# A change to a kernel

A Trainium2 kernel in Tile. Each change is traced through the code before it is run; then its result is given, and at the end why.

## The inputs

From the reference program:

~~~python
D_MODEL = 2048
BATCH = 1
SEQ = 256
DEPTH = 2
GRID_W = 64
MIX_WIDTH = D_MODEL
HALF = MIX_WIDTH // 2
HEAD_DIM = 128
NA_HEADS = HALF // HEAD_DIM
NA_WIN_ROWS_MAX = 8
NA_WIN_COLS = 16
HG_HEADS = HALF // HEAD_DIM
HG_EXPAND = 128
HG_FDIM = HG_HEADS * HG_EXPAND
HG_VDIM = HALF // HG_HEADS
HG_CHUNK = 64
POOL_WINDOWS = (2, 4, 8, 16)
POOL_GROUPS = len(POOL_WINDOWS)
POOL_GROUP_DIM = HALF // POOL_GROUPS
GQA_Q_HEADS = HALF // HEAD_DIM
GQA_KV_HEADS = 2
KV_W = GQA_KV_HEADS * HEAD_DIM
Q_BLOCK = 128
ROPE_THETA = 10000.0
FFN_HIDDEN = -(-8 * D_MODEL // (3 * 256)) * 256
AB_IN = 3 * HALF + 2 * HG_FDIM + HG_FDIM + 2 * HALF
CD_IN = HALF + HALF + 2 * KV_W
N_AB = (DEPTH + 1) // 2
N_CD = DEPTH // 2
DN_ALPHA = (2 * DEPTH) ** 0.25
DN_BETA = (8 * DEPTH) ** -0.25
LN_EPS = 1e-5
RMS_EPS = 1e-6
kernel_name = "hybrid_natten_hgrn2_pool_gqa_encoder"
_drawn_inputs = setup_inputs
def setup_inputs(seed: int = 0) -> dict:
    key = jax.random.key(seed)
    ks = jax.random.split(key, 19)
    n = jax.random.normal
    f32 = jnp.float32
    return {
        "x": n(ks[0], (BATCH, SEQ, D_MODEL), f32),
        "ab_w_in": n(ks[1], (N_AB, D_MODEL, AB_IN), f32) * D_MODEL ** -0.5,
        "ab_w_out": n(ks[2], (N_AB, MIX_WIDTH, D_MODEL), f32) * (MIX_WIDTH ** -0.5 * DN_BETA),
        "na_rpb": 0.1 * n(ks[3], (N_AB, NA_HEADS, 2 * NA_WIN_ROWS_MAX - 1, 2 * NA_WIN_COLS - 1), f32),
        "hg_lb_logits": 0.5 * n(ks[4], (N_AB, HG_FDIM), f32),
        "hg_norm_w": 1.0 + 0.1 * n(ks[5], (N_AB, HALF), f32),
        "cd_w_in": n(ks[6], (N_CD, D_MODEL, CD_IN), f32) * D_MODEL ** -0.5,
        "cd_w_out": n(ks[7], (N_CD, MIX_WIDTH, D_MODEL), f32) * (MIX_WIDTH ** -0.5 * DN_BETA),
        "pool_w": n(ks[8], (N_CD, POOL_GROUPS, POOL_GROUP_DIM, POOL_GROUP_DIM), f32) * POOL_GROUP_DIM ** -0.5,
        "pool_scale": 1.0 + 0.1 * n(ks[9], (N_CD, HALF), f32),
        "d_q_norm": 1.0 + 0.1 * n(ks[10], (N_CD, HEAD_DIM), f32),
        "d_k_norm": 1.0 + 0.1 * n(ks[11], (N_CD, HEAD_DIM), f32),
        "ln_mix_g": 1.0 + 0.1 * n(ks[12], (DEPTH, D_MODEL), f32),
        "ln_mix_b": 0.02 * n(ks[13], (DEPTH, D_MODEL), f32),
        "ffn_w_gate": n(ks[14], (DEPTH, D_MODEL, FFN_HIDDEN), f32) * D_MODEL ** -0.5,
        "ffn_w_up": n(ks[15], (DEPTH, D_MODEL, FFN_HIDDEN), f32) * D_MODEL ** -0.5,
        "ffn_w_down": n(ks[16], (DEPTH, FFN_HIDDEN, D_MODEL), f32) * (FFN_HIDDEN ** -0.5 * DN_BETA),
        "ln_ffn_g": 1.0 + 0.1 * n(ks[17], (DEPTH, D_MODEL), f32),
        "ln_ffn_b": 0.02 * n(ks[18], (DEPTH, D_MODEL), f32),
    }
def setup_inputs(seed=0):
    import zlib
    import numpy as np
    out = dict(_drawn_inputs(seed))
    spreads = {}
    factors = {'na_rpb': 8.0, 'hg_norm_w': 3.546, 'd_q_norm': 8.0, 'd_k_norm': 8.0, 'pool_scale': 2.727}
    for name, (base, spread) in spreads.items():
        noise = np.random.default_rng([zlib.crc32(name.encode()), seed]).standard_normal(out[name].shape)
        drawn = base * np.exp(spread * noise) if base else spread * noise
        out[name] = __import__('jax').numpy.asarray(drawn.astype(out[name].dtype))
    for name, factor in factors.items():
        out[name] = (out[name] * factor).astype(out[name].dtype)
    return out
~~~

## The kernel

This version passes the check below. Parts that the changes do not touch are left out, as marked.

~~~python
import math
from contextlib import ExitStack
import numpy as np
import concourse.bass as bass
import concourse.tile as tile
from concourse import mybir
from concourse._compat import with_exitstack
from concourse.masks import make_identity
F32 = mybir.dt.float32
F32R = mybir.dt.float32r
I32 = mybir.dt.int32
AF = mybir.ActivationFunctionType
ALU = mybir.AluOpType
PSUM = bass.MemoryType.PSUM
P = 128
T = 256
NT = T // P
D = 2048
KT = D // P
NCH = 512
HEADS = 8
HID = 5632
NHC = HID // NCH
# ... lines 24 to 28 left out
ALPHA = 4.0 ** 0.25
# ... lines 30 to 33 left out
A_Q, A_K, A_V, H_Q, H_FF, H_FB, H_I, H_G = (8 * i for i in range(8))
def ab_plan():
    def chunk(kind, i):
        if kind in ("g", "v"):
            return [(H_G if kind == "g" else A_V) + 4 * i + a for a in range(4)]
        first, second = {"hgz": (H_FF, H_FB), "hgq": (H_Q, H_I), "qk": (A_Q, A_K)}[kind]
        return [first + 2 * i, first + 2 * i + 1, second + 2 * i, second + 2 * i + 1]
    return [((kind, i), chunk(kind, i)) for kind, i in AB_ORDER]
def cd_plan():
    return [
        ("kv", list(range(16, 20))),
        (("q", 0), list(range(8, 12))),
        (("q", 1), list(range(12, 16))),
        (("c", 0), list(range(0, 4))),
        (("c", 1), list(range(4, 8))),
    ]
AB_ORDER = (('hgz', 0), ('hgq', 0), ('hgz', 1), ('hgq', 1), ('g', 0), ('v', 0), ('qk', 0), ('qk', 1), ('hgz', 2), ('hgq', 2), ('hgz', 3), ('hgq', 3), ('v', 1), ('qk', 2), ('qk', 3), ('g', 1))
AB_OUT_GROUPS = (2, 0, 1, 3)
CD_OUT_GROUPS = (2, 0, 3, 1)
# ... lines 53 to 62 stand in the diff
    mult, add, sub = ALU.mult, ALU.add, ALU.subtract
    cp = ctx.enter_context(tc.tile_pool(name="cp", bufs=1))
    wp = ctx.enter_context(tc.tile_pool(name="wp", bufs=1))
    ap_ = ctx.enter_context(tc.tile_pool(name="acts", bufs=1))
    sm = ctx.enter_context(tc.tile_pool(name="sm", bufs=4))
    banks = {}
    def open_banks(kind):
        if banks:
# ... lines 71 to 90 stand in the diff
        return nc.tensor.transpose(o, src, eye)
    def split(hi, lo, src):
        nc.scalar.copy(hi, src)
        return nc.vector.tensor_tensor(lo, src, hi.bitcast(F32), op=sub).ins
    pending = []
    rings = [(wp, 4)]
    turn = [0]
    def open_ring(pool, bufs):
        rings.append((pool, bufs))
        turn[0] = -12
    ahead = []
    held = [0]
    last_load = [None]
    low = []
    first = [True]
    idle_work = []
    def load_half(src, between=()):
        behind = ahead if held[0] > 0 else ()
        held[0] -= 1
        slots = [r for r in rings for _ in range(r[1])]
        pool, bufs = rings[0] if turn[0] < 0 else slots[turn[0] * 3 % len(slots) if len(slots) % 3 else turn[0] % len(slots)]
        turn[0] += 1
        with tc.high_priority(offset=400):
            raw = wp.tile([P, 2, NCH], F32, tag="raw", name="raw", bufs=4)
            hi = pool.tile([P, 2, NCH], F32R, tag="whi", name="whi", bufs=bufs)
            lo = pool.tile([P, 2, NCH], F32R, tag="wlo", name="wlo", bufs=bufs)
            parts = 1 + len(between)
            n = 2 // parts
            for i in range(parts):
                if i:
                    between[i - 1]()
                s = slice(i * n, (i + 1) * n)
                load = nc.sync.dma_start(raw[:, s, :], src[:, s, :])
                if first[0]:
                    tc.keep_in_program_order(load)
                last_load[0] = load.ins
                with ExitStack() as order:
                    for ins in behind:
                        order.enter_context(tc.issue_after(ins))
                    low.append(split(hi[:, s, :], lo[:, s, :], raw[:, s, :]))
        return hi, lo
    def two(k):
        return k, k + 1
    later = []
    def half_done(n=1):
        for entry in list(later):
            entry[0] -= n
            if entry[0] <= 0:
                later.remove(entry)
                entry[1]()
    def mm_chunk(halves, lhs, outs, tok_major=False, after=None, before=None):
        n = len(halves)
        loaded = []
        def step():
            if next(pending[0], None) is None:
                pending.pop()
        def mms(i, tok, pin=False, kks=(0, 1)):
# ... lines 148 to 158 stand in the diff
            for tok in range(NT):
                for i in range(n):
                    if pending and i >= FIRST_STEP:
                        step()
                    mms(i, tok, True)
                    if pending and tok == 0:
                        held[0] = HELD
                while pending:
                    step()
# ... lines 168 to 174 stand in the diff
                        for work in idle_work[:2]:
                            work()
                    del idle_work[:2]
                for kks in ((0,), (1,)) if before and i == 0 else ((0, 1),):
                    for tok in range(NT):
                        mms(i, tok, kks=kks)
                half_done()
            if after:
                for tok in range(NT):
                    after(tok)
    def rstd_of(var, n, scale=None, eps=LN_EPS):
        r = sm.tile([P, 8], F32, tag="rstd", name="rstd", bufs=6)
        if scale is None:
            nc.vector.tensor_scalar(r[:, :n], var, eps, None, op0=add)
        else:
            nc.vector.tensor_scalar(r[:, :n], var, scale, eps, op0=mult, op1=add)
        nc.gpsimd.tensor_tensor(r[:, :n], r[:, :n], mhalf[:, :n], op=ALU.pow)
        return r
    def new_xT():
        xh = [ap_.tile([P, KT, P], F32R, tag=f"xTh{t}", name=f"xTh{t}") for t in range(NT)]
        xl = [ap_.tile([P, KT, P], F32R, tag=f"xTl{t}", name=f"xTl{t}") for t in range(NT)]
        return xh, xl
    def new_yT():
        yh = ap_.tile([P, 4, T], F32R, tag="yTh", name="yTh", bufs=4)
        yl = ap_.tile([P, 4, T], F32R, tag="yTl", name="yTl", bufs=4)
        return yh, yl
    def x_lhs(xT):
        return lambda tok, k: (xT[0][tok][:, k, :], xT[1][tok][:, k, :])
    def y_lhs(groups):
        def f(tok, k):
            g = groups[k // 4]
            s = slice(tok * P, (tok + 1) * P)
            return g[0][:, k % 4, s], g[1][:, k % 4, s]
        return f
    def transpose4(src, hi, lo, ahead_by=0):
        t = trp()
        for k in range(4):
            transpose(t[:, k * P : (k + 1) * P], src[:, k * P : (k + 1) * P], ident)
        v = t.rearrange("p (k t) -> p k t", k=4)
        with tc.high_priority(offset=ahead_by):
            return split(hi, lo, v)
    def split_tile(pool, shape, src, tag, bufs=1):
        hi = pool.tile(shape, F32R, tag=tag + "h", name=tag + "h", bufs=bufs)
        lo = pool.tile(shape, F32R, tag=tag + "l", name=tag + "l", bufs=bufs)
# ... lines 219 to 227 stand in the diff
        return pair[0][ix], pair[1][ix]
    def new_stats():
        return [sm.tile([P, 4, 6], F32, tag=f"st{t}", name=f"st{t}", bufs=1) for t in range(NT)]
    def residual_tools(res, gam, bet, betT, stats, defer=False):
        def evac(tok, n, psum, start, last):
            r = res[tok][:, n * NCH : (n + 1) * NCH]
            if start:
                nc.vector.scalar_tensor_tensor(r, r, ALPHA, psum, op0=mult, op1=add)
            else:
                nc.vector.tensor_tensor(r, r, psum, op=add)
            if last:
                nc.vector.bn_stats(stats[tok][:, n, :], r)
        def norm(tok, xT=None, out_rows=None):
            mv = sm.tile([P, 2], F32, tag="mv", name="mv", bufs=2)
            nc.vector.bn_aggr(mv, stats[tok])
            rstd = rstd_of(mv[:, 1:2], 1)
            def cols(j):
                s = slice(j * NCH, (j + 1) * NCH)
                return res[tok][:, s], gam[:, s], bet[:, s]
            def centre(j):
                r, g, _ = cols(j)
                return nc.vector.scalar_tensor_tensor(r, r, mv[:, 0:1], g, op0=sub, op1=mult)
            def scale(j):
                r, _, b = cols(j)
                return nc.vector.scalar_tensor_tensor(r, r, rstd[:, 0:1], b, op0=mult, op1=add)
            def store(j):
                nc.sync.dma_start(out_rows[tok * P : (tok + 1) * P, j * NCH : (j + 1) * NCH], cols(j)[0])
            if out_rows is None:
                for j in range(4):
                    dve = centre(j)
                for j in range(4):
                    r = cols(j)[0]
                    act = nc.scalar.activation(r, r, AF.Copy, scale=rstd[:, 0:1])
                ahead[:] = [dve.ins, act.ins]
                pending.append(flip(tok, xT))
            else:
                for j in (3, 0, 1):
                    tc.keep_in_program_order(centre(j))
                r, _, b = cols(3)
                nc.scalar.activation(r, r, AF.Copy, scale=rstd[:, 0:1])
                nc.gpsimd.tensor_tensor(r, r, b, op=add)
                for j in (0, 1, 2):
                    if j == 2:
                        tc.keep_in_program_order(centre(j))
                    tc.keep_in_program_order(scale(j))
                    store(j)
                store(3)
        def flip(tok, xT):
            for j in range(4):
                s = slice(j * NCH, (j + 1) * NCH)
                r = res[tok][:, s]
                with tc.high_priority(offset=1000):
                    t = mxp() if j % 2 else trp()
                    for k in range(4):
                        tc.keep_in_program_order(transpose(t[:, k * P : (k + 1) * P], r[:, k * P : (k + 1) * P], ident))
                    for part in range(2):
                        for k in range(4):
                            hi, lo = xT[0][tok][:, 4 * j + k, :], xT[1][tok][:, 4 * j + k, :]
                            tk, bk = t[:, k * P : (k + 1) * P], betT[:, 4 * j + k : 4 * j + k + 1]
                            if part == 0:
                                act = nc.scalar.activation(hi, tk, AF.Identity, bias=bk)
                            else:
                                dve = nc.vector.scalar_tensor_tensor(lo, tk, bk, hi.bitcast(F32), op0=add, op1=sub)
                if defer:
                    idle_work.append(lambda r=r, s=s: nc.vector.tensor_tensor(r, r, bet[:, s], op=add))
                else:
                    nc.gpsimd.tensor_tensor(r, r, bet[:, s], op=add)
                if j == 3:
                    ahead[:] = [dve.ins, act.ins]
                yield j
        return evac, norm
    def load_gb(pool, i, which):
        g = pool.tile([P, D], F32, tag="gam", name="gam", bufs=1)
        b = pool.tile([P, D], F32, tag="bet", name="bet", bufs=1)
        nc.sync.dma_start(g, a[f"ln_{which}_g"][i : i + 1, :].to_broadcast([P, D]))
        nc.sync.dma_start(b, a[f"ln_{which}_b"][i : i + 1, :].to_broadcast([P, D]))
        bT = pool.tile([P, 64], F32, tag="betT", name="betT", bufs=1)[:, :KT]
        nc.sync.dma_start(bT, a[f"ln_{which}_bT"][i])
        return g, b, bT
    def out_proj(w, order, groups, res, gb):
        evac, norm = residual_tools(res, *gb, new_stats(), True)
        lhs = y_lhs(groups)
        xT = new_xT()
        for n in range(4):
            outs = [acc() for _ in range(NT)]
            halves = [(w[n, 2 * g + i], two(4 * g + 2 * i)) for g in order for i in range(2)]
            def after(tok):
                with tc.high_priority(offset=1000 if n == 3 else 0):
                    evac(tok, n, outs[tok], True, True)
                    if n == 3:
                        norm(tok, xT)
            mm_chunk(halves, lhs, outs, tok_major=(n == 3), after=after)
# ... lines 320 to 326 stand in the diff
            s = slice(2 * SEVEN[0], 2 * SEVEN[0] + 2 * n)
            nc.vector.tensor_tensor(xs[:, t], xT[0][t][:, s, :].bitcast(F32), xT[1][t][:, s, :].bitcast(F32), op=add)
            yield
        x11, x12, x21, x22 = (xs[:, t, e : 2 * n : 2, :] for t in range(2) for e in range(2))
        e, f, g, h = (fs[:, i] for i in range(4))
        nc.vector.tensor_tensor(e, x22, x21, op=sub)
        nc.vector.tensor_tensor(f, e, x11, op=add)
        yield
        nc.vector.tensor_tensor(g, x11, x21, op=sub)
        nc.vector.tensor_tensor(h, x12, f, op=sub)
        yield
        hi, lo = split_tile(sp, [P, 4, n, P], fs, "fm")
        for i, p in enumerate(SEVEN):
# ... lines 340 to 408 stand in the diff
        def whole(c, first):
            gouts = [acc() for _ in range(NT)]
            sil = {}
            def silu(tok):
                if sps:
                    sil[tok] = sps[0].tile([P, NCH], F32, tag=f"g{tok}", name=f"g{tok}", bufs=1)
                else:
                    sil[tok] = mix_pool.tile([P, NCH], F32, tag="sil", name="sil", bufs=3)
                nc.scalar.activation(sil[tok], gouts[tok], AF.Silu)
            mm_chunk([(w[c, i][:, :2], (2 * i, 2 * i + 1)) for i in range(8)], lhs, gouts, tok_major=first, after=silu)
            uouts = [mxp() for _ in range(NT)]
            y = new_yT()
            def gated(tok):
# ... lines 422 to 432 stand in the diff
                    if next(making[0], "end") == "end":
                        return
            later.append([1, make])
        def change_rooms():
            close_mix()
# ... lines 438 to 486 stand in the diff
        for p in probs:
            t = trp().rearrange("p (k q) -> p k q", k=NT)
            for kt in range(NT):
                for qt in range(NT):
                    transpose(t[:, kt, qt * P : (qt + 1) * P], p[:, qt, kt * P : (kt + 1) * P], ident)
            pts.append(split_tile(pool, [P, NT, T], t, "pt", 2))
        o = mxp().rearrange("p (h q) -> p h q", h=2)
        for h, pt in enumerate(pts):
            for kt in range(NT):
                mm3(o[:, h, :], v_of(h, kt), at(pt, slice(None), kt), kt == 0, kt == NT - 1)
        return o
    def exp_rows(pool, src, nm):
        e = pool.tile([P, NT, T], F32, tag="e", name="e", bufs=2)
        z = sm.tile([P, NT], F32, tag="z", name="z")
        for qt in range(NT):
            nc.scalar.activation(e[:, qt, :], src[:, qt, :], AF.Exp, bias=nm[:, qt : qt + 1], accum_out=z[:, qt : qt + 1])
        rz = sm.tile([P, NT], F32, tag="rz", name="rz")
        nc.vector.reciprocal(rz, z)
        for qt in range(NT):
            nc.vector.tensor_scalar(e[:, qt, :], e[:, qt, :], rz[:, qt : qt + 1], None, op0=mult)
        return e
    def ab_mixer(mp, xT, yT):
        x0s = [None]
        def load_x(i):
# ... lines 511 to 515 left out
            s = slice(2 * i, 2 * i + n)
            r = slice(2 * i % 4, 2 * i % 4 + n)
            x0 = x0s[0]
            def part(tok):
                with tc.high_priority(offset=400):
                    tc.keep_in_program_order(nc.sync.dma_start(x0[:, tok, r], a["xT"][tok, :, s, :]))
                    split(xT[0][tok][:, s, :], xT[1][tok][:, s, :], x0[:, tok, r])
# ... lines 523 to 530 left out
        lg, ex, rs, lbp, lb, om = (sm.tile([P, HEADS], F32, name=n, bufs=1) for n in ("lg", "ex", "rs", "lbp", "lb", "om"))
        def constants_in():
            first[0] = False
            with tc.issue_after(last_load[0]):
# ... lines 535 to 538 left out
            nc.vector.tensor_tensor(ex, lg, lg, op=sub)
            nc.scalar.activation(ex, ex, AF.Exp)
            nc.vector.reciprocal(rs, ex)
            nc.vector.tensor_tensor(lbp, ex, rs, op=mult)
            nc.vector.tensor_tensor(lb, lbp, lbp, op=sub)
            nc.vector.tensor_scalar(om, lb, -1.0, 1.0, op0=mult, op1=add)
        lhs = x_lhs(xT)
        obn, hg, vn = {}, {}, {}
        def pair(tag, bufs=2):
            return mp.tile([P, 2, T], F32, tag=tag, name=tag, bufs=bufs)
        def nat(outs, scale=None):
            t = mp.tile([P, NT, NCH], F32, tag="nat", name="nat", bufs=2)
            for tok in range(NT):
                if scale is None:
                    nc.scalar.copy(t[:, tok, :], outs[tok])
                else:
                    nc.scalar.activation(t[:, tok, :256], outs[tok][:, :256], AF.Copy, scale=scale)
                    nc.scalar.copy(t[:, tok, 256:], outs[tok][:, 256:])
# ... lines 557 to 565 left out
        def hgz(i, outs):
            t = nat(outs)
            st = {}
            for d, col in (("f", 0), ("b", 256)):
# ... lines 570 to 573 left out
                nc.scalar.activation(k, z, AF.Sigmoid, scale=-1.0)
                for h in range(2):
                    c = 2 * i + h
                    nc.vector.tensor_scalar(f[:, h, :], sg[:, h, :], om[:, c : c + 1], lb[:, c : c + 1], op0=mult, op1=add)
                    nc.vector.tensor_scalar(k[:, h, :], k[:, h, :], om[:, c : c + 1], None, op0=mult)
                st["P" + d], st["k" + d] = f, k
            hg[i] = st
        def hgq(i, outs):
            st = hg.pop(i)
# ... lines 583 to 585 left out
            for tok in range(NT):
                nc.scalar.copy(t[:, tok, :], outs[tok][:, :256])
                nc.scalar.copy(v[:, tok, :], outs[tok][:, 256:])
# ... lines 589 to 592 left out
            nc.vector.tensor_tensor(q, z, sg, op=mult)
# ... lines 594 to 597 left out
            def scores(kk, qq, cross):
                m = mxp().rearrange("p (g t) -> p g t", g=4)
                for h in range(2):
                    for s in range(NT):
                        r = 1 - s if cross else s
                        nc.tensor.matmul(
                            m[:, 2 * h + s, :],
                            kk[:, h, s * P : (s + 1) * P],
# ... lines 606 to 612 left out
            for l, m in enumerate(LEVELS + (P,)):
                def cut(x, which):
                    return x.rearrange("p h (b w m) -> p (h b) w m", w=2, m=m)[:, :, which, :]
                qq, kk = pair("qq"), pair("kk")
                nc.vector.tensor_tensor(cut(qq, 1), cut(q, 1), cut(Pf, 1), op=mult)
                nc.vector.tensor_tensor(cut(qq, 0), cut(q, 0), cut(Pb, 0), op=mult)
                nc.vector.tensor_tensor(cut(kk, 0), cut(kf, 0), cut(Qf, 0), op=mult)
                nc.vector.tensor_tensor(cut(kk, 1), cut(kb, 1), cut(Qb, 1), op=mult)
                r = scores(kk, qq, m == P)
                if l == 0:
                    nc.scalar.copy(att[:, 0], r)
                elif m == P:
                    nc.scalar.copy(att[:, 1], r)
                else:
                    nc.vector.copy_predicated(att[:, 0], mask(l), r)
                if m < P:
# ... lines 629 to 631 left out
                    nc.vector.tensor_tensor(cut(Qf, 0), cut(Qf, 0), total(Pf, 1, m - 1), op=mult)
                    nc.vector.tensor_tensor(cut(Qb, 1), cut(Qb, 1), total(Pb, 0, 0), op=mult)
                    nc.vector.tensor_tensor(cut(Pf, 1), cut(Pf, 1), total(Pf, 0, m - 1), op=mult)
                    nc.vector.tensor_tensor(cut(Pb, 0), cut(Pb, 0), total(Pb, 1, 0), op=mult)
            kk = pair("kk")
# ... lines 637 to 684 left out
        def natten(i, outs):
# ... lines 686 to 700 left out
            for h in range(2):
# ... lines 702 to 707 left out
                for qt in range(NT):
                    nc.vector.tensor_tensor_reduce(
# ... lines 710 to 712 left out
                        scale=1.0,
# ... lines 714 to 726 left out
        for c, ((kind, i), _) in enumerate(ab_plan()):
            outs = [acc() for _ in range(NT)]
# ... lines 729 to 732 left out
    def cd_constants(pool):
        cc = pool.tile([P, NT, P], F32, name="cc", bufs=1)
        sn = pool.tile([P, NT, P], F32, name="sn", bufs=1)
        nc.sync.dma_start(cc, a["rope_cos"])
        nc.sync.dma_start(sn, a["rope_sin"])
        nw = {}
        for n in ("q", "k"):
            nw[n] = pool.tile([P, P], F32, name=f"nw{n}", bufs=1)
            nc.sync.dma_start(nw[n], a[f"d_{n}_norm"][0:1, :].to_broadcast([P, P]))
        nc.vector.tensor_scalar(nw["q"], nw["q"], QSCALE, None, op0=mult)
        pscale = pool.tile([P, 64], F32, name="pscale", bufs=1)[:, :8]
        nc.sync.dma_start(pscale, a["pool_scale"])
        rcount = pool.tile([P, 4, 2, EDGE], F32, name="rcount", bufs=1)
        nc.sync.dma_start(rcount, a["rcount"])
        band = pool.tile([P, 4, NT, T], F32R, name="band", bufs=1)
        for g in range(0, 4, 2):
            s = slice(g, g + 2)
            raw = wp.tile([P, 2, NT, T], F32, tag="raw", name="braw", bufs=4)
            nc.sync.dma_start(raw, a["band"][:, s])
            nc.scalar.copy(band[:, s], raw)
        return cc, sn, nw, pscale, rcount, band
    def cd_mixer(mp, consts, xT, yT):
        cc, sn, nw, pscale, rcount, band = consts
        lhs = x_lhs(xT)
# ... lines 757 to 811 left out
        def pool(j, outs):
# ... lines 813 to 815 left out
            for gg in range(2):
# ... lines 817 to 842 left out
                for dt in range(2):
                    k = 2 * gg + dt
                    sc = pscale[:, 2 * g + dt : 2 * g + dt + 1]
                    hi, lo = yT[j][0][:, k, :], yT[j][1][:, k, :]
                    nc.scalar.activation(hi, y_ps[:, dt, :], AF.Identity, scale=sc)
                    nc.vector.scalar_tensor_tensor(lo, y_ps[:, dt, :], sc, hi.bitcast(F32), op0=mult, op1=sub)
        waiting = []
        for c, (kind, _) in enumerate(cd_plan()):
            outs = [acc() for _ in range(NT)]
# ... lines 852 to 854 left out
            elif kind[0] == "q":
                for work in waiting:
# ... lines 857 to 860 left out
            else:
                pool(kind[1], outs)
                while waiting:
                    waiting.pop()()
    xT = new_xT()
    yT = [new_yT() for _ in range(4)]
    with tc.tile_pool(name="wab", bufs=1) as wab:
        rings.append((wab, 2))
        with tc.tile_pool(name="ab", bufs=1) as mp:
            ab_mixer(mp, xT, yT)
    rings.pop()
    rp = ctx.enter_context(tc.tile_pool(name="res", bufs=1))
    res = [rp.tile([P, D], F32, name=f"res{t}") for t in range(NT)]
    for tok in range(NT):
        nc.sync.dma_start(res[tok], a["x"][tok * P : (tok + 1) * P, :])
    def later_pool(stack, name):
        return stack.enter_context(tc.tile_pool(name=name, bufs=1, reuse_waits="tile"))
    kept = ExitStack()
    def keep(name):
        return later_pool(kept, name)
    def layer_end(i, w, groups, yT, last):
        stack = ExitStack()
        open_ring(later_pool(stack, f"fr{i}"), 7 - 4 * i)
        fp = later_pool(stack, f"f{i}")
        def close():
            del rings[1:]
            stack.close()
            kept.close()
        xT = out_proj(w, groups, yT, res, load_gb(fp, i, "mix"))
        return ffn(i, xT, res, fp, close, keep, last)
    consts = []
    xT = layer_end(0, a["ab_out"], AB_OUT_GROUPS, yT, False)
    yT = [new_yT() for _ in range(4)]
    with tc.tile_pool(name="cd", bufs=1, reuse_waits="tile") as mp:
# ... lines 895 to 897 left out
def constants():
# ... lines 899 to 908 left out
    for g, w in enumerate(POOL_WINDOWS):
        lo, hi = np.clip(pos - w // 2, 0, T), np.clip(pos + w // 2, 0, T)
# ... lines 911 to 942 left out
def pairs(gate, up):
# ... lines 944 to 993 left out
~~~

## The check

Each version is built for the chip and then run in the instruction-level simulator with its race detector on. The run must end, and the outputs must be finite and agree with the reference within bounds. A version can fail by a data race, a semaphore race, a deadlock, NaN or inf, wrong values, a read of memory that it has not written, or a refusal by the build. The simulator fills memory that was never written with NaN and refuses most reads of bytes that still belong to an earlier tile. Tile gives a tile its slot at its first write; tiles of one tag take their slots in the order in which the code first writes them, while other ready work may be reordered; a deadlock over slots is found when the kernel is built.

## Change 1, to the kernel above

~~~diff
--- before.py
+++ after.py
@@ -53,10 +53,11 @@
 FIRST_STEP = 5
 HELD = 6
 FREE = 7
-PHASES = ((0, 1, 2), (3, 4, 5, 6), (7, 8, 9, 10))
-SEVEN = (5, 6, 7)
-PAIRS = (0, 1, 5, 2, 6, 3, 7, 4)
-BEHIND = (10, 4, 0)
+ROUNDS = (((2, 3), (0, 1)), ((4, 5), (2, 3)), ((6, 7), (4, 5)), ((8, 9), (6, 7)), ((10,), (8,)))
+LAST = (9, 10)
+SEVEN = (4, 5, 6, 7)
+PLAIN = (0, 1, 2, 3)
+GAPS = (2, 1, 1, 2)
 @with_exitstack
 def trunk(ctx: ExitStack, tc: tile.TileContext, a, out):
     nc = tc.nc
@@ -71,20 +72,18 @@
             banks["stack"].close()
         stack = ctx.enter_context(ExitStack())
         pool = stack.enter_context(tc.tile_pool(name="ps", bufs=1, space=PSUM, reuse_waits="tile"))
-        banks.update(stack=stack, pool=pool, kind=kind, side=0)
+        banks.update(stack=stack, pool=pool, kind=kind)
     def bank(tag, bufs):
         return banks["pool"].tile([P, NCH], F32, tag=tag, name=tag, bufs=bufs)
-    def side_bank(other=False):
-        return bank("ab"[banks["side"] ^ other] + "side", 4)
     open_banks("uses")
     mhalf = cp.tile([P, 32], F32, name="mhalf")[:, :8]
     nc.gpsimd.memset(mhalf, -0.5)
     ident = cp.tile([P, P], F32, name="ident")
     make_identity(nc, ident)
     def acc():
-        return bank("acc", 3) if banks["kind"] == "uses" else side_bank()
+        return bank("acc", 3 if banks["kind"] == "uses" else 4)
     def trp():
-        return bank("tr", 2) if banks["kind"] == "uses" else side_bank(True)
+        return bank("tr", 2) if banks["kind"] == "uses" else bank("un", 4)
     def mxp():
         return bank("mx", 3)
     def transpose(o, src, eye):
@@ -148,11 +147,15 @@
             hi, lo = loaded[i]
             for kk in kks:
                 xh, xl = lhs(tok, halves[i][1][kk])
-                first = i == 0 and kk == 0
-                last = i == n - 1 and kk == 1
-                mm3(outs[tok], (xh, xl), (hi[:, kk, :], lo[:, kk, :]), first, last, pin)
+                to = halves[i][2] if len(halves[i]) > 2 else 0
+                same = [j for j in range(n) if len(halves[j]) < 3 or halves[j][2] == to]
+                first = i == same[0] and kk == 0
+                last = i == same[-1] and kk == 1
+                o = outs[tok][to] if len(halves[i]) > 2 else outs[tok]
+                mm3(o, (xh, xl), (hi[:, kk, :], lo[:, kk, :]), first, last, pin)
         if tok_major:
-            for i, (src, _) in enumerate(halves):
+            for i, half in enumerate(halves):
+                src = half[0]
                 if pending and i >= FREE:
                     held[0] = 1
                 loaded.append(load_half(src))
@@ -168,7 +171,8 @@
                 if after:
                     after(tok)
         else:
-            for i, (src, _) in enumerate(halves):
+            for i, half in enumerate(halves):
+                src = half[0]
                 loaded.append(load_half(src, before(i) if before else ()))
                 if i >= n // 2:
                     with tc.issue_after(low[-1]):
@@ -219,9 +223,9 @@
         if src is not None:
             split(hi, lo, src)
         return hi, lo
-    def mm3(o, lhs, rhs, start, stop, pin=False):
+    def mm3(o, lhs, rhs, start, stop, pin=False, **more):
         for n, (a, b) in enumerate(((1, 0), (0, 0), (0, 1))):
-            ins = nc.tensor.matmul(o, lhs[a], rhs[b], start=start and n == 0, stop=stop and n == 2)
+            ins = nc.tensor.matmul(o, lhs[a], rhs[b], start=start and n == 0, stop=stop and n == 2, **more)
             if pin:
                 tc.keep_in_program_order(ins)
     def at(pair, *ix):
@@ -320,7 +324,7 @@
         return xT
     def forms_of(sp, xT, out):
         n = len(SEVEN)
-        xs = sp.tile([P, NT, 2 * n, P], F32, tag="rs", name="xs", bufs=1)
+        xs = sp.tile([P, NT, 2 * n, P], F32, tag="rs", name="xs", bufs=2)
         fs = sp.tile([P, 4, n, P], F32, tag="z", name="fs", bufs=1)
         yield
         for t in range(NT):
@@ -340,69 +344,97 @@
             x = lambda t, k: (xT[0][t][:, k, :], xT[1][t][:, k, :])
             e, f, g, h = (at((hi, lo), slice(None), j, i) for j in range(4))
             out[p] = {"11": x(0, 2 * p), "12": x(0, 2 * p + 1), "22": x(1, 2 * p + 1), "e": e, "f": f, "g": g, "h": h}
-    def load_seven(sp, src, behind, split_behind):
-        with ExitStack() as order:
-            order.enter_context(tc.high_priority(offset=400))
-            if behind:
-                order.enter_context(tc.issue_after(behind))
-            raw = sp.tile([P, 4, NCH], F32, tag="rs", name="rs", bufs=1)
-            hi = sp.tile([P, 7, NCH], F32R, tag="sh", name="sh", bufs=2)
-            lo = sp.tile([P, 7, NCH], F32R, tag="sl", name="sl", bufs=2)
+    def load_seven(sp, src):
+        with tc.high_priority(offset=400):
+            raw = sp.tile([P, 4, NCH], F32, tag="rs", name="rs", bufs=2)
+            hi = sp.tile([P, 4, NCH], F32R, tag="sh", name="sh", bufs=2)
+            lo = sp.tile([P, 4, NCH], F32R, tag="sl", name="sl", bufs=2)
+            zh = sp.tile([P, NCH], F32R, tag="zh", name="zh", bufs=4)
+            zl = sp.tile([P, NCH], F32R, tag="zl", name="zl", bufs=4)
             z = sp.tile([P, 4, NCH], F32, tag="z", name="z", bufs=1)
             last_load[0] = nc.sync.dma_start(raw, src).ins
-            if split_behind:
-                order.enter_context(tc.issue_after(split_behind))
-            nc.scalar.copy(hi[:, :3], raw[:, :3])
+            nc.scalar.copy(hi[:, 0], raw[:, 0])
             nc.vector.tensor_tensor(z[:, :2], raw[:, 0:3:2], raw[:, 3:4].to_broadcast([P, 2, NCH]), op=add)
             nc.vector.tensor_tensor(z[:, 2], z[:, 0], raw[:, 2], op=add)
             nc.vector.tensor_tensor(z[:, 3], z[:, 2], raw[:, 1], op=add)
-            nc.vector.tensor_tensor(lo[:, :3], raw[:, :3], hi[:, :3].bitcast(F32), op=sub)
-            split(hi[:, 3:], lo[:, 3:], z)
-        return lambda i: (hi[:, i, :], lo[:, i, :])
-    SEVEN_ORDER = ((0, "11", "p1"), (5, "f", "p6"), (3, "e", "p5"), (4, "g", "p7"), (1, "12", "c11"), (2, "h", "c12"), (6, "22", "c21"))
-    def unit(sp, pairs, sevens, w, lhs, forms, yT, opening, read=None):
-        b = {n: side_bank() for n in ("c11", "c21", "c12", "c22")}
-        begun = set()
-        left = {n: 4 * (len(pairs) - len(sevens)) // 2 for n in b}
-        for _, _, n in SEVEN_ORDER:
-            left[n] = left.get(n, 0) + len(sevens)
+            nc.vector.tensor_tensor(lo[:, 0], raw[:, 0], hi[:, 0].bitcast(F32), op=sub)
+            split(hi[:, 1:], lo[:, 1:], z[:, :3])
+            split(zh, zl, z[:, 3])
+        return lambda i: (hi[:, i, :], lo[:, i, :]), (zh, zl)
+    BEGIN = ((0, "11", "c11"), (3, "f", "c12"), (1, "e", "c22"), (2, "g", "c21"))
+    def unit(sp, w, lhs, forms, y, down, flips):
+        def run(n):
+            for _ in range(n):
+                next(down, None)
+        run(2)
+        while flips:
+            flips.pop(0)()
+        b = {n: bank("un", 4) for n in ("c11", "c12", "c22", "c21")}
+        edge = {}
+        for i, (p, gap) in enumerate(zip(SEVEN, GAPS)):
+            wt, edge[p] = load_seven(sp, w[p])
+            for j, x, name in BEGIN:
+                mm3(b[name], forms[p][x], wt(j), i == 0, i == len(SEVEN) - 1)
+            if i == len(SEVEN) - 1:
+                with tc.high_priority(offset=1000):
+                    g0, g1 = (sp.tile([P, NCH], F32, tag=n, name=n, bufs=1) for n in ("g0", "g1"))
+                    nc.scalar.copy(g0, b["c11"])
+                    nc.vector.tensor_tensor(g1, b["c12"], g0, op=sub)
+                    nc.vector.tensor_tensor(b["c12"], g1, b["c22"], op=sub)
+                    nc.vector.tensor_tensor(g1, g1, b["c21"], op=sub)
+                    nc.scalar.activation(b["c21"], g1, AF.Copy, scale=-1.0)
+                    nc.vector.tensor_tensor(b["c22"], g1, b["c22"], op=sub)
+            run(gap)
+        left = {n: 4 * len(PLAIN) // 2 + (n != "c22") * len(SEVEN) for n in b}
         def product(name, x, wt):
             left[name] -= 1
-            mm3(b[name], x, wt, name not in begun, left[name] == 0)
-            begun.add(name)
-        behind = [low[-n] if opening and n else None for n in BEHIND]
-        for p in pairs:
-            if p in sevens:
-                if "p1" not in b:
-                    b.update((n, side_bank(True)) for n in ("p1", "p6", "p5", "p7"))
-                wt = load_seven(sp, w[p], behind.pop(0), read[-1] if read and p != sevens[0] else None)
-                for i, x, name in SEVEN_ORDER:
-                    product(name, forms[p][x], wt(i))
-            else:
-                for n, ks in ((0, (2 * p, 2 * p + 1)), (1, (2 * p + 1, 2 * p))):
-                    hi, lo = load_half(w[p][:, 2 * n : 2 * n + 2])
+            mm3(b[name], x, wt, False, left[name] == 0, skip_group_check=True)
+        for p, s in zip(PLAIN, SEVEN):
+            hi, lo = load_half(w[s][:, 1:3])
+            for i, x, name in ((0, "12", "c11"), (1, "h", "c12")):
+                product(name, forms[s][x], (hi[:, i, :], lo[:, i, :]))
+            product("c21", forms[s]["22"], edge[s])
+            half_done()
+            for n, ks in ((0, (2 * p, 2 * p + 1)), (1, (2 * p + 1, 2 * p))):
+                hi, lo = load_half(w[p][:, 2 * n : 2 * n + 2])
+                for tok in range(NT):
+                    for kk in range(2):
+                        product(f"c{tok + 1}{n + 1}", lhs(tok, ks[kk]), (hi[:, kk, :], lo[:, kk, :]))
+                half_done()
+        with tc.high_priority(offset=1000):
+            for tok in range(NT):
+                g = sp.tile([P, NCH], F32, tag=f"g{tok}", name=f"g{tok}", bufs=1)
+                nc.scalar.activation(g, b[f"c{tok + 1}1"], AF.Silu)
+                nc.vector.tensor_tensor(g, g, b[f"c{tok + 1}2"], op=mult)
+                s = slice(tok * P, (tok + 1) * P)
+                flips.append(lambda g=g, s=s: transpose4(g, y[0][:, :, s], y[1][:, :, s], 1000))
+    def down_steps(w, chunks, ys, res, start):
+        lhs = y_lhs(ys)
+        for n in range(4):
+            outs = [acc() for _ in range(NT)]
+            r = [res[tok][:, n * NCH : (n + 1) * NCH] for tok in range(NT)]
+            fresh = start and n < 2
+            if not fresh:
+                with tc.high_priority(offset=400):
                     for tok in range(NT):
-                        for kk in range(2):
-                            product(f"c{tok + 1}{n + 1}", lhs(tok, ks[kk]), (hi[:, kk, :], lo[:, kk, :]))
-                    half_done()
-        with tc.high_priority(offset=1000):
-            g0, w_, v, x = (sp.tile([P, NCH], F32, tag=n, name=n, bufs=1) for n in ("g0", "g1", "u0", "u1"))
-            nc.scalar.copy(g0, b["p1"])
-            nc.vector.tensor_tensor(w_, g0, b["p6"], op=sub)
-            nc.vector.tensor_tensor(v, w_, b["p5"], op=add)
-            nc.vector.tensor_tensor(w_, w_, b["p7"], op=add)
-            nc.vector.tensor_tensor(x, w_, b["p5"], op=add)
-            nc.vector.tensor_tensor(g0, g0, b["c11"], op=add)
-            nc.scalar.activation(g0, g0, AF.Silu)
-            nc.vector.tensor_tensor(v, b["c12"], v, op=sub)
-            nc.vector.tensor_tensor(w_, w_, b["c21"], op=add)
-            nc.scalar.activation(w_, w_, AF.Silu)
-            nc.vector.tensor_tensor(x, b["c22"], x, op=sub)
-            banks["side"] ^= 1
-            for tok, (g, u) in enumerate(((g0, v), (w_, x))):
-                nc.vector.tensor_tensor(g, g, u, op=mult)
-                s = slice(tok * P, (tok + 1) * P)
-                later.append([2 + tok, lambda g=g, s=s: transpose4(g, yT[0][:, :, s], yT[1][:, :, s], 1000)])
+                        nc.scalar.activation(outs[tok], r[tok], AF.Copy, scale=ALPHA if start else 1.0)
+            steps = [(c, ci, i) for ci, c in enumerate(chunks) for i in range(2)]
+            for c, ci, i in steps:
+                hi, lo = load_half(w[n, 2 * c + i])
+                for tok in range(NT):
+                    for kk in range(2):
+                        begin = (c, i, kk) == (chunks[0], 0, 0)
+                        end = (c, i, kk) == (chunks[-1], 1, 1)
+                        x = lhs(tok, 4 * ci + 2 * i + kk)
+                        mm3(outs[tok], x, (hi[:, kk, :], lo[:, kk, :]), fresh and begin, end, skip_group_check=not fresh)
+                half_done()
+                if (c, i) == (chunks[-1], 1):
+                    for tok in range(NT):
+                        if fresh:
+                            nc.vector.scalar_tensor_tensor(r[tok], r[tok], ALPHA, outs[tok], op0=mult, op1=add)
+                        else:
+                            nc.scalar.copy(r[tok], outs[tok])
+                yield
     def ffn(layer, xT, res, mix_pool, close_mix, keep, last):
         lhs = x_lhs(xT)
         w = a[f"gu{layer}"]
@@ -422,11 +454,15 @@
                 with tc.high_priority(offset=1000):
                     nc.vector.tensor_tensor(sil[tok], sil[tok], uouts[tok], op=mult)
                 s = slice(tok * P, (tok + 1) * P)
-                later.append([(4 if first else 2) + tok, lambda: read.append(transpose4(sil[tok], y[0][:, :, s], y[1][:, :, s], 0 if first else 1000))])
+                work = lambda: transpose4(sil[tok], y[0][:, :, s], y[1][:, :, s], 0 if first else 1000)
+                if first:
+                    later.append([4 + tok, work])
+                else:
+                    flips.append(work)
             mm_chunk([(w[c, i][:, 2:], (2 * i + 1, 2 * i)) for i in range(8)], lhs, uouts, after=gated)
             return y
         stack = ExitStack()
-        forms, making, sps, read = {}, [], [], []
+        forms, making, sps, flips = {}, [], [], []
         def make():
             with tc.issue_after(low[-1]):
                 for _ in range(2):
@@ -438,49 +474,54 @@
             sps.append(later_pool(stack, f"sp{layer}"))
             making.append(forms_of(sps[0], xT, forms))
             later.append([1, make])
-        nxt = cdp = None
-        groups = {}
-        for pi, chunks in enumerate(PHASES):
-            end = pi == len(PHASES) - 1
-            for c in chunks:
-                if c < 2:
-                    groups[c] = whole(c, c == 0)
-                    if c == 0:
-                        later.append([6, change_rooms])
-                    else:
-                        open_banks("sides")
-                else:
-                    groups[c] = new_yT()
-                    unit(sps[0], PAIRS, SEVEN, w[c], lhs, forms, groups[c], pi and c == chunks[0], read if pi == 0 else None)
-            gl = [groups[c] for c in chunks]
-            if end:
-                stack.close()
-                open_banks("uses")
-                cdp = None if last else keep("cdc")
-                open_ring(keep(f"er{layer}"), 4)
-                open_ring(later_pool(stack, f"e{layer}"), 3)
-                fp = later_pool(stack, f"g{layer}")
-                nxt = None if last else new_xT()
-            stats = new_stats()
-            evac, norm = residual_tools(res, None, None, None, stats)
-            for n in range(4):
-                if cdp and n == 1:
-                    consts.extend(cd_constants(cdp))
-                if end and n == 1:
-                    evac, norm = residual_tools(res, *load_gb(fp, layer, "ffn"), stats)
-                outs = [acc() for _ in range(NT)]
-                halves = [(a[f"down{layer}"][n, 2 * c + i], two(4 * ci + 2 * i)) for ci, c in enumerate(chunks) for i in range(2)]
-                def after(tok):
-                    with tc.high_priority(offset=1000 if end and n == 3 else 0):
-                        evac(tok, n, outs[tok], pi == 0, end)
-                        if end and n == 3:
-                            norm(tok, nxt, out if last else None)
-                mm_chunk(halves, y_lhs(gl), outs, tok_major=(end and n == 3), after=after)
-            if not end:
-                banks["side"] ^= 1
-        if end:
-            rings.pop()
-            stack.close()
+        groups = {c: None for c in range(2)}
+        groups[0] = whole(0, True)
+        later.append([6, change_rooms])
+        groups[1] = whole(1, False)
+        open_banks("units")
+        wd = a[f"down{layer}"]
+        for units, chunks in ROUNDS:
+            down = down_steps(wd, chunks, [groups[c] for c in chunks], res, chunks[0] == 0)
+            for c in units:
+                groups[c] = new_yT()
+                unit(sps[0], w[c], lhs, forms, groups[c], down, flips)
+        stack.close()
+        open_banks("uses")
+        cdp = None if last else keep("cdc")
+        open_ring(keep(f"er{layer}"), 4)
+        open_ring(later_pool(stack, f"e{layer}"), 3)
+        turn[0] = -8
+        fp = later_pool(stack, f"g{layer}")
+        nxt = None if last else new_xT()
+        stats = new_stats()
+        evac, norm = residual_tools(res, None, None, None, stats)
+        yl = y_lhs([groups[c] for c in LAST])
+        def some(ns, order):
+            return [(wd[n, 2 * LAST[ci] + i], two(4 * ci + 2 * i), j) for ci, j, n in order for i in range(2)]
+        def both(tok):
+            for j in range(2):
+                evac(tok, j, outs[tok][j], False, True)
+        outs = [[acc(), None] for _ in range(NT)]
+        for tok in range(NT):
+            outs[tok][1] = mxp()
+        def before(i):
+            if i == 2:
+                while flips:
+                    flips.pop(0)()
+            return ()
+        mm_chunk(some((0, 1), [(ci, j, j) for ci in range(2) for j in range(2)]), yl, outs, after=both, before=before)
+        if cdp:
+            consts.extend(cd_constants(cdp))
+        evac, norm = residual_tools(res, *load_gb(fp, layer, "ffn"), stats)
+        ends = [[acc(), mxp()] for _ in range(NT)]
+        def after(tok):
+            with tc.high_priority(offset=1000):
+                for j in range(2):
+                    evac(tok, 2 + j, ends[tok][j], False, True)
+                norm(tok, nxt, out if last else None)
+        mm_chunk(some((2, 3), [(ci, j, 2 + j) for j in range(2) for ci in range(2)]), yl, ends, tok_major=True, after=after)
+        rings.pop()
+        stack.close()
         return nxt
     def attend(pool, probs, v_of):
         pts = []
~~~

### Trace

1. The hunks in diff order:
 - Constants: `ROUNDS`, `LAST`, `SEVEN` (now four pairs), `PLAIN`, `GAPS`; `PHASES`, `PAIRS`, `BEHIND` go.
 - Banks: kind "units" has tags `acc` (4) and `un` (4); the sides go.
 - `mms`/`mm_chunk`: a half may carry an output index.
 - `mm3` forwards `**more`.
 - `forms_of`: `rs` gets 2 slots.
 - `load_seven`: `sh`/`sl` have 4 rows, new `zh`/`zl` with 4 slots.
 - `unit`: products in two parts, with PSUM rewritten by ACT/DVE in between.
 - `down_steps`: a generator; residual carried into PSUM.
 - `ffn`: `flips`, rounds, and a last phase with two chunks of two outputs each.

2. PSUM count. "uses": 3+2+3 = 8. "units": 4+4 = 8. Does anything call `mxp` under "units"? `transpose4` uses `trp`, which is `un`; `whole` runs before `open_banks("units")`. No.

3. SBUF of `sp`, bytes per partition. Old: rs 8192, sh+sl 57344, z 8192, fm 12288, g0/g1/u0/u1 8192, in all 94208. New: rs 16384, sh+sl 32768, zh+zl 16384, z 8192, fm 16384, g0/g1 4096, in all 94208. The total is unchanged. `xs` is 2·8·128 = 2048 elements, as is `raw`; `fs` 4·4·128 = 2048, as is `z`.

4. Algebra. Rows: B11=raw0, B21=raw1, B22=raw2, B12=raw3. z0=B11+B12, z1=B22+B12, z2=z0+B22, z3=z2+B21. `hi[:, 1:]` takes z0..z2, so `BEGIN` gives c11=x11·B11 (p1), c12=f·z2 (p6), c22=e·z0 (p5), c21=g·z1 (p7), the pairings of the old order. Rewrite: g1=p6−p1; c12=p6−p1−p5; g1=p6−p1−p7; c21=p1−p6+p7; c22=p6−p1−p7−p5. The old code subtracted v=p1−p6+p5 from c12, added w=p1−p6+p7 to c21 and subtracted w+p5 from c22: all equal. Expanding C12: (x12−f)B22−p1+p6−p5 = x12B22+x11B12. Correct.
 Does pair 4 need another DRAM layout as a "seven" pair? The plain path reads rows as gate 2p, gate 2p+1, up 2p+1, up 2p, exactly B11, B21, B22, B12. The host lines are left out, but both printed readers agree on one layout.

5. Second part. `w[s][:, 1:3]` loads B21, B22; "12" goes to c11, "h" to c12, "22" with z3 to c21. Counts: 4·4//2 = 8, plus 4 except c22. Plain gives each bank 4 pairs·2 = 8, and the others get 4 more. 12/12/12/8 match, so `stop` falls on the last product.

6. Does a matmul with start False add to the values ACT/DVE wrote? The begin group starts with start True over 128×512, setting every bit; by the Trainium skill's PSUM page VectorE/ScalarE writes leave the bits alone and the next matmul adds. The three products per `mm3` all have start False. Each DVE line has one PSUM input (`b["c12"], g0`; `g1, b["c22"]`), and all outputs there are fp32.

7. Slots in a unit. `zh` 4 slots: four edges live until `product("c21", ...)`, then the next unit reuses them. `sh` 2 slots are freed by each begin product. Tag `g0`: the earlier unit's g is read by the flips, popped before the new `g0`; the temporary is finished before the Silu tile of that tag. For unit 2 the earlier tile is `sil` of chunk 1, also flipped first. The `un` tags: two flip tiles, then four b tiles, each waiting on a tile whose readers precede it. No cycle.

8. Down pacing. Two chunks: 4·2·2 = 16 yields; a unit runs 2+2+1+1+2 = 8, two units 16. Round (10,)/(8,): 8 yields, 8 runs. The evacuation precedes the yield, so nothing is lost. Chunks 0..8 in rounds plus `LAST` 9, 10 make 11.

9. Is a y read before its flips? Unit 2 starts with two steps of chunk 0 only, whose transposes ran through `later` [4+tok]; then the flips of chunk 1; the list order (n=0: chunk 0, 0, 1, 1) puts chunk 1 at step 3, in the gap after the flips. Middle trip: unit 6 does two steps on chunk 4, flips 5, then chunk 5. Unit 10 reads chunk 8, flipped in unit 9. `yTh` has 4 slots: two read, two written; group 4 takes group 0's after its down ended.

10. Residual. Round 0: n=0,1 fresh, `r*ALPHA+psum`; n=2,3 load ALPHA·r by ACT and copy back; later rounds use scale 1.0. Deferred `bet` adds: 8 entries, consumed two at a time at i=4..7 of the up chunk of `whole(0)`, before any unit.
 Are the bits of the `acc` bank set where start is never True? Round 0 with n=0 and n=1 writes 2+2 = 4 tiles with start True, which covers all four slots if slots are taken in rotation. Afterwards the banks of `acc` see only full-width matmuls and never a transpose. If a freed slot were retaken at once, a bank that last held `tr` transposes would have only its last 128 columns' bits set, and values would be wrong. The printed lines do not show the slot choice; `n < 2` matches rotation. This stays a risk, not a shown fault.

11. Last phase. Halves for the first chunk: outputs 0,0,1,1,0,0,1,1; `same` for 0 is [0,1,4,5], so start at 0 and stop at 5; for 1, 2 and 7. Chunk 10 is read from i=4; `before(2)` pops its flips earlier. They read g after `stack.close()`. Could a new pool's tile overwrite g first? `turn[0] = -8` puts the 8 loads of this chunk in `wp`; constants and `load_gb` are traced after it, and `reuse_waits="tile"` makes later writers wait for g's readers. Closed.

12. Last tok-major chunk keeps 8 halves resident. Slots 4+4+3 = 11, turns 0..7 times 3 mod 11: 0,3,6,9,1,4,7,10, i.e. three of `wp`, three of `er`, two of `e`. None exceeds its pool. The following mixer with 8 slots steps by 3 mod 8, a permutation. `acc`: `outs` 2, `ends` 2 over 3 slots; the fourth waits on `both`. `mx` is alike, and `ends[1][1]` is first written at i=4, ahead of the flip steps from i=5. Statistics are written for n=0..3 before `norm`. The pin chain has no reverse edge.

13. Lambdas: `work` closes over per-call `tok`, `s`; unit flips bind g and s as defaults. `both` runs before `evac` is rebound, and even then both act on the same `res` and `stats`. `read` has no printed user left.

14. Weighing. No certain fault was found. The riskiest new access is the start-False matmul onto the ACT-written `acc` tile, closed by `fresh = start and n < 2` under rotation of four slots; if that does not hold, the result is wrong values. The forecast is a pass.

Verdict before the run: it passes the check (chance of passing: 77 in 100).

### Result

The version passed the check. It also gave the right result on a Trainium2 chip.

## Why change 1 passed

A near version deadlocked:

~~~text
DeadlockException: Deadlock detected!
Tile whi_10007 (needed by I-10010, InstTensorCopy from kernel.py::92) is waiting for a slot of tag 'whi' (without tag= or offset=, a tile's tag is its name) of pool 'wp' (bufs=4); all of that tag's slots are held by whi_10001, whi_9983, whi_9989, whi_9995.
Tile raw_10261 (needed by I-10264, InstDMACopy from kernel.py::122) is waiting for a slot of tag 'raw' (without tag= or offset=, a tile's tag is its name) of pool 'wp' (bufs=4); all of that tag's slots are held by raw_10006, raw_10012, raw_10243, raw_10255.
If the tiles on a line above must be live at the same time, raise bufs= for their tag or give some of them another tag.
[cut]
~~~

From that version to this one:

~~~diff
--- before.py
+++ after.py
@@ -491,4 +491,5 @@
         open_ring(keep(f"er{layer}"), 4)
         open_ring(later_pool(stack, f"e{layer}"), 3)
+        turn[0] = -8
         fp = later_pool(stack, f"g{layer}")
         nxt = None if last else new_xT()
~~~

The easiest place to break is the last `mm_chunk(..., tok_major=True, after=after)`. It traces all 8 loads before its two `tok` passes, each pass reads all 8 halves, and the pinned matmuls (`keep_in_program_order`) keep the first pass ahead of the second, so 8 `whi`/`wlo` pairs must be live together.

The code's rule is `rings[0] if turn[0] < 0`, otherwise `turn[0] * 3 % len(slots)`, here with 4+4+3 = 11 slots. `turn[0] = -8` sends the preceding chunk's 8 loads to `wp` (turns -8 to -1). The last chunk then has turns 0 to 7 and slots 0, 3, 6, 9, 1, 4, 7, 10: three in `wp`, three in `er`, two in `e`.

Without the line, `open_ring` leaves -12. The preceding chunk takes -12 to -5 and the last takes -4 to 3: four in `wp`, then slots 0, 3, 6, 9, two of them again in `wp`. That is six resident halves for four slots.

The message agrees: `whi_10007` waits for tag `whi` of `wp` (bufs=4), held by `whi_9983`, `whi_9989`, `whi_9995` and `whi_10001`. They are likely the chunk's first four halves. The `raw_10261` wait is likely downstream of it. The only differing line is the `turn[0]` assignment.

The trace in hindsight. The forecast was right. Steps 11 and 12 decided it: they count 8 loads into `wp` and then turns 0 to 7 with three, three and two slots, which is exactly what the near version loses.

Recounted and found right: the 94208 bytes, the product counts 12/12/12/8, the 16 and 8 yields, and the rewrite algebra.

Steps 4 and 10 leaned on unseen matter, the host's weight layout and Tile's slot choice. The pass and the right result on the chip settle both for this build: the weights are read correctly, and start-False matmuls add onto the ACT-written `acc` tiles. A general rotation rule is not shown.

To carry over. When a change alters how many weight halves are loaded between opening a ring and a token-major chunk, recount the turn counter at that chunk's first load. Check that its resident halves per pool stay within that pool's `bufs`.
